# A change to a kernel

A Trainium2 kernel in raw Bass. Each change is traced through the code before it is run; then its result is given, and at the end why.

## The inputs

From the reference program:

~~~python
D_MODEL = 1024
BATCH = 1
SEQ = 1024
DEPTH = 1
MLA_HEADS = 8
MLA_Q_RANK = 384
MLA_KV_RANK = 256
MLA_NOPE = 128
MLA_ROPE = 64
MLA_V = 128
MLA_WIDTH = MLA_HEADS * MLA_V
RET_HEADS = 4
RET_QK = 256
RET_V = 512
RET_WIDTH = RET_HEADS * RET_V
RET_CHUNK = 128
ATTN_BLOCK = 128
ROPE_THETA = 10000.0
EPS = 1e-6
IN_SIZES = (MLA_Q_RANK, MLA_KV_RANK, MLA_ROPE, MLA_WIDTH,
            RET_HEADS * RET_QK, RET_HEADS * RET_QK, RET_WIDTH, RET_WIDTH,
            D_MODEL, D_MODEL)
IN_TOTAL = 384 + 256 + 64 + 1024 + 1024 + 1024 + 2048 + 2048 + 1024 + 1024
kernel_name = "hybrid_mla_retention_gated_block"
_drawn_inputs = setup_inputs
def setup_inputs(seed: int = 0) -> dict:
    key = jax.random.key(seed)
    ks = jax.random.split(key, 17)
    f32 = jnp.float32
    def w(k, shape, fan_in):
        return jax.random.normal(k, shape, f32) * (fan_in ** -0.5)
    def gain(k, shape):
        return 1.0 + 0.02 * jax.random.normal(k, shape, f32)
    x = jax.random.normal(ks[0], (BATCH, SEQ, D_MODEL), f32)
    c = jax.random.normal(ks[1], (BATCH, D_MODEL), f32)
    positions = (jnp.arange(SEQ, dtype=jnp.int32)[None, :]
                 + jax.random.randint(ks[2], (BATCH, 1), 0, 1024, dtype=jnp.int32))
    return {
        "x": x,
        "c": c,
        "positions": positions,
        "w_ada": w(ks[3], (DEPTH, D_MODEL, 3 * D_MODEL), D_MODEL),
        "b_ada": 0.02 * jax.random.normal(ks[4], (DEPTH, 3 * D_MODEL), f32),
        "g_pre": gain(ks[5], (DEPTH, D_MODEL)),
        "w_in": w(ks[6], (DEPTH, D_MODEL, IN_TOTAL), D_MODEL),
        "g_q": gain(ks[7], (DEPTH, MLA_Q_RANK)),
        "w_q_up": w(ks[8], (DEPTH, MLA_Q_RANK, MLA_HEADS * (MLA_NOPE + MLA_ROPE)), MLA_Q_RANK),
        "g_kv": gain(ks[9], (DEPTH, MLA_KV_RANK)),
        "w_kv_up": w(ks[10], (DEPTH, MLA_KV_RANK, MLA_HEADS * (MLA_NOPE + MLA_V)), MLA_KV_RANK),
        "g_ret": gain(ks[11], (DEPTH, RET_WIDTH)),
        "w_proj_mla": w(ks[12], (DEPTH, MLA_WIDTH, D_MODEL), MLA_WIDTH),
        "w_proj_ret": w(ks[13], (DEPTH, RET_WIDTH, D_MODEL), RET_WIDTH),
        "w_out": w(ks[14], (DEPTH, D_MODEL, D_MODEL), D_MODEL),
        "g_final": gain(ks[15], (D_MODEL,)),
    }
def setup_inputs(seed=0):
    import zlib
    import numpy as np
    out = dict(_drawn_inputs(seed))
    spreads = {}
    factors = {'b_ada': 2.751, 'g_pre': 4.631, 'g_q': 8.0, 'g_kv': 8.0, 'g_ret': 8.0, 'g_final': 2.849}
    for name, (base, spread) in spreads.items():
        noise = np.random.default_rng([zlib.crc32(name.encode()), seed]).standard_normal(out[name].shape)
        drawn = base * np.exp(spread * noise) if base else spread * noise
        out[name] = __import__('jax').numpy.asarray(drawn.astype(out[name].dtype))
    for name, factor in factors.items():
        out[name] = (out[name] * factor).astype(out[name].dtype)
    return out
~~~

## The kernel

This version passes the check below. Parts that the changes do not touch are left out, as marked.

~~~python
from contextlib import ExitStack
import numpy as np
import concourse.bass as bass
from concourse import mybir
F32 = mybir.dt.float32
F32R = mybir.dt.float32r
I32 = mybir.dt.int32
ALU = mybir.AluOpType
ACT = mybir.ActivationFunctionType
AX = mybir.AxisListType
P = 128
S = 1024
D = 1024
KD = D // P
NT = S // P
HALF = 512
EPS = 1e-6
Q_RANK, KV_RANK, ROPE = 384, 256, 64
KQ, KKV = Q_RANK // P, KV_RANK // P
H_MLA, NOPE, V_MLA = 8, 128, 128
SCALE = float(NOPE + ROPE) ** -0.5
H_RET, RET_QK, RET_V = 4, 256, 512
# ... lines 23 to 33 left out
KB = 1024
# ... lines 35 to 49 left out
SEQ = [("l", K_PE)] + [("l", n) for n in range(K_PE)]
# ... lines 51 to 57 left out
R_V = len(SEQ)
V_GROUPS, V_PARTS = H_RET, KD // 2
SEQ += [("r", n) for n in range(V_GROUPS * V_PARTS)]
FILL_UNITS = V_GROUPS * NT
R_MERGE = len(SEQ)
# ... lines 63 to 68 left out
QUADS = KD // 2
# ... lines 70 to 76 left out
SUM_BANKS, OTHER_BANKS = (6, 7, 5, 3), (1, 2, 4, 0)
ON_OTHER = (1, 3, 4)
# ... lines 79 to 97 stand in the diff
FORMS, FORM_SLOTS = 7, 5
FORM_AT = (24, 16, 28, 20, 32)
SUMS = 4
# ... lines 101 to 106 left out
WEIGHED_ASIDE = (3, 0, 1, 1)
CHUNKS = [1, 1, 1, 1, 2, 2, 2, 2]
BEFORE = [sum(CHUNKS[:i]) for i in range(NT + 1)]
FILL_START = 42
# ... lines 111 to 114 left out
CHUNK_STEPS = H_RET * NT
class Layer:
    def __init__(self, nc, sem, a, t, d, out, pools):
        self.nc, self.a, self.t, self.d, self.out = nc, a, t, d, out
        self.ones_r = t["ones_r"]
        def at(name, offset, shape, dt=F32):
            return nc.alloc_sbuf_tensor_at(name, shape, dt, offset=BASE + offset)
# ... lines 122 to 185 left out
        self.y_ret = [z("y_ret_stage_%d" % n, kb, [P, 4, P]) for n, kb in enumerate((36, 38, 32, 34))]
# ... lines 187 to 189 left out
        self.ret_t = [place[:, n, :] for place in (self.merge_t, late_t) for n in range(2)]
# ... lines 191 to 196 left out
        for n, (hi, lo) in enumerate(places):
            self.y_hi.append(at("y_hi_%d" % n, hi, [P, S], F32R))
            self.y_lo.append(at("y_lo_%d" % n, lo, [P, S], F32R))
            self.y_raw.append(at("y_raw_%d" % n, lo, [P, S]))
        self.t_raw, self.t_hi, self.t_lo = [], [], []
# ... lines 202 to 210 stand in the diff
        self.fifth_out = z("fifth_products", 16, [P, QUADS, HALF])
        self.second_out = z("first_and_sixth_products", 32, [P, QUADS, HALF])
# ... lines 213 to 225 left out
        stage_at = small.next
# ... lines 227 to 239 left out
                        z("v_stage_3", 96, [P, 2, HALF], F32R)]
# ... lines 241 to 248 stand in the diff
        self.silu_c = small.sb("silu_c", [P, KD])
# ... lines 250 to 258 left out
    def semaphores(self, sem):
# ... lines 260 to 267 stand in the diff
        self.squared = sem("squared")
# ... lines 269 to 290 left out
        self.w_lo_ready = sem("w_lo_ready")
# ... lines 292 to 299 stand in the diff
        self.form_summed = sem("form_product_summed")
# ... lines 301 to 307 left out
        self.split_lo_ready = sem("split_lo_ready")
# ... lines 309 to 316 stand in the diff
        self.gate_step = sem("gate_step")
        self.v_hi_ready = sem("v_hi_ready")
        self.v_lo_ready = sem("v_lo_ready")
        self.v_stored = [sem("v_stored_%d" % n) for n in range(3)]
        self.qk_loaded = [sem("qk_loaded_%d_then_t_operand_loaded_%d" % (n, n)) for n in range(2)]
        self.v_loaded = sem("v_head_loaded")
        self.head_gate_loaded = [sem("head_gate_then_second_block_loaded_%d" % n) for n in range(2)]
# ... lines 324 to 330 stand in the diff
        self.pt_lo_ready = sem("pt_lo_ready")
        self.pv_done = sem("pv_done")
        self.y_done = sem("y_done")
        self.y_stored = [sem("y_stored_%d_then_t_operand_loaded_%d" % (n, 2 + n)) for n in range(2)]
# ... lines 335 to 353 left out
        self.stats_done = sem("stats_done")
# ... lines 355 to 366 stand in the diff
        self.t_hi_ready = self.c_hi_ready
        self.t_lo_ready = self.c_lo_ready
        self.second_loaded = self.head_gate_loaded
        self.w_sums = self.form_sums
        self.ret_summed = sem("ret_product_summed")
        self.copied = self.rot_made
        self.c_full = self.h_full_ready
# ... lines 374 to 379 left out
        self.merge_step = sem("merge_step")
        self.merge_added = sem("merge_added")
# ... lines 382 to 392 left out
    def counts(self):
        self.filled = self.set_filled = 0
        self.fill_plan, self.set_plan = [], []
        done = FILL_START
# ... lines 397 to 399 left out
        for n in range(CHUNK_STEPS):
            first, between, last = 12 * max(n - 3, 0), n - 7, 16 * (n - CHUNK_STEPS + 4)
# ... lines 402 to 407 left out
        self.done, self.free, self.splits, self.store_count = {}, {}, {}, [0, 0, 0]
# ... lines 409 to 474 left out
        place = self.v_part_hi[(r - R_V) % V_PARTS] if R_V <= r < R_MERGE else self.w_hi[:, r % RING, :]
        return place[:, 0:self.weight(r)[1]]
    def lo_place(self, r):
        place = self.v_part_lo[(r - R_V) % V_PARTS] if R_V <= r < R_MERGE else self.w_lo[:, r % RING, :]
# ... lines 479 to 504 left out
        group, part = divmod(r - R_V, V_PARTS)
# ... lines 506 to 526 left out
        product, quad = divmod(u, QUADS)
# ... lines 528 to 561 left out
    def fill_product(self, m):
# ... lines 563 to 568 left out
        if pair % 4 in (0, 3):
            part, m = divmod(m, 12)
            half, m = divmod(m, 6)
            return 2 * pair + half, 2 * part + m // 3, m % 3
        half, m = divmod(m, UNIT)
        return 2 * pair + half, m // 3, m % 3
    def fill_unit_end(self, unit):
        pair, half = divmod(unit, 2)
# ... lines 577 to 589 left out
    def v_slot(self, unit):
        return 2 if unit in (1, FILL_UNITS - 1) else unit % 2
# ... lines 592 to 608 left out
    def set_units(self, step):
        done = self.units_after(self.set_plan, step)
# ... lines 611 to 627 stand in the diff
    def ret_bank(self, u):
        product, quad = divmod(u, QUADS)
        return (OTHER_BANKS if product in ON_OTHER else SUM_BANKS)[quad]
    def ret_block(self, tensor, gated):
        product, quad = divmod(gated, QUADS)
# ... lines 633 to 640 stand in the diff
# ... lines 641 to 669 left out
        for half in range(2):
# ... lines 671 to 733 left out
        for slot in range(4):
# ... lines 735 to 752 left out
        is_k, part = divmod(tile, 2)
# ... lines 754 to 844 left out
    def load_t(self, sp, unit):
        z_set, part = divmod(unit, 2 * KD)
        tile, half = divmod(part, 2)
# ... lines 848 to 852 left out
    def sync_retention(self, sp):
        d = self.d
        units = 0
        for n in range(CHUNK_STEPS):
# ... lines 857 to 870 left out
            if n + 4 < CHUNK_STEPS:
# ... lines 872 to 941 stand in the diff
        if product not in SECOND_BLOCK:
            return
        e = quad + (QUADS if product == 5 else 0)
        if e == 0:
            sp.wait_ge(self.yr_done, CHUNK_STEPS)
        elif e >= 2:
            before = QUADS * (1 if e < 6 else 5) + (e - 2) % QUADS
# ... lines 949 to 951 left out
    def load_set0(self, sp, k):
# ... lines 953 to 958 left out
        for half in range(2):
            sp.wait_ge(self.y_stored[half], 16 * 2 * (k + 1))
        sp.dma_start(self.y_raw[k][:, :], self.d["y_mla"][k]).then_inc(self.set_loaded[k], 16)
# ... lines 962 to 968 stand in the diff
            sp.wait_ge(self.merge_added, 2 * KD - 1 + gated)
        tile = (lambda n: self.d["act_t"][H_MLA + GATES + KD + n])
        sp.dma_start(self.ret_t[place].rearrange("p (a n) -> p a n", n=P), self.ret_block(tile, gated))\
            .then_inc(self.ret_t_loaded[place], 16)
    def load_out_weight(self, sp, k):
# ... lines 974 to 986 stand in the diff
# ... lines 987 to 999 left out
            if u == 13:
                for gated in range(2, T_PLACES):
# ... lines 1002 to 1008 stand in the diff
                sp.wait_ge(self.w_sums, W_SUMS_FROM + QUADS * len(SUMMED))
# ... lines 1010 to 1031 left out
        for done in self.out_stored:
# ... lines 1033 to 1037 left out
    def gpsimd(self, pool):
# ... lines 1039 to 1073 left out
        for n in range(2, CHUNK_STEPS):
            if n == 9:
                for unit in range(units, FILL_UNITS):
# ... lines 1077 to 1108 stand in the diff
        for product in SUMMED:
            for quad in range(QUADS):
# ... lines 1111 to 1113 left out
                if product in SECOND_BLOCK:
                    e = quad + (QUADS if product == 5 else 0)
                    pool.wait_ge(self.second_loaded[e % 2], SECOND_FROM + 16 * (e // 2 + 1))
                    second = self.w_second[:, e % 2, :]
# ... lines 1118 to 1121 left out
                else:
                    pool.wait_ge(self.w_lo_ready, R_RET + QUADS * (product - 1) + quad + 1)
                    first, other = (kept, raw) if product == 2 else (raw, kept)
# ... lines 1125 to 1305 left out
        for half in range(2):
# ... lines 1307 to 1313 left out
        elif n in (1, 2, 3, 6):
# ... lines 1315 to 1331 left out
        source = self.out_stage[out]
# ... lines 1333 to 1371 left out
        elif s in self.v_splits:
# ... lines 1373 to 1488 left out
    def split_set(self, act, k):
        act.wait_ge(self.set_loaded[k], 16)
        self.nc.scalar.activation(self.y_hi[k][:, :], self.y_raw[k][:, :], ACT.Copy).then_inc(self.set_hi_ready, 1)
    def high_t(self, act, product, g):
        act.wait_ge(self.t_operand_loaded[g], OPERAND_FROM[g] + 16 * (product + 1))
        place = 4 * (product % 2) + g
        self.nc.scalar.activation(self.t_hi[place][:, :, :], self.t_raw[place][:, :, :], ACT.Copy).then_inc(self.t_hi_ready, 1)
    def low_t(self, dve, product, g):
        dve.wait_ge(self.t_hi_ready, T_FROM + T_GROUPS * product + g + 1)
        place = 4 * (product % 2) + g
        self.nc.vector.tensor_tensor(self.t_lo[place][:, :, :], self.t_raw[place][:, :, :],
                                     self.t_hi[place][:, :, :].bitcast(F32), ALU.subtract).then_inc(self.t_lo_ready, 1)
    def split_out_weight(self, act, k):
        act.wait_ge(self.set_loaded[k], 32)
        self.nc.scalar.activation(self.out_hi[k][:, :], self.out_raw[k][:, :], ACT.Copy).then_inc(self.out_hi_ready, 1)
# ... lines 1504 to 1509 stand in the diff
            act.wait_ge(self.ret_summed, u + 1)
            self.split_weight(act, R_RET + u + RING)
            if product < 3:
# ... lines 1513 to 1523 stand in the diff
            if u == GATE_ROW_AT + KD:
                act.wait_ge(self.gate_step, KD)
                nc.scalar.activation(self.gate_hi[:, :], self.gate[:, :], ACT.Copy).then_inc(self.gate_step, 1)
# ... lines 1527 to 1544 left out
        product, quad = divmod(u, QUADS)
# ... lines 1546 to 1553 left out
        product, quad = divmod(u, QUADS)
# ... lines 1555 to 1564 left out
    def whole_turns(self, dve, b):
# ... lines 1566 to 1568 left out
        done = 7 * (1 - b)
# ... lines 1570 to 1576 left out
    def reduced_angles(self, dve, b):
        nc = self.nc
        ang, turns = self.ang[b][:, :], self.turns[b][:, :]
        done = 7 * (1 - b)
        for i, part in enumerate((TURN_1, TURN_2, TURN_3)):
# ... lines 1582 to 1591 left out
    def rot_products(self, dve, r):
        kind, i = SEQ[r]
        first = kind == "a"
# ... lines 1595 to 1600 left out
        for part in range(2):
# ... lines 1602 to 1606 left out
        done = 0
# ... lines 1608 to 1772 left out
        bank = self.p[:, self.form_bank(pair, (2, 3, None, 4, 1)[n - 2]), :]
        done = SUMS + 5 * pair
        second, third, fourth = self.out_stage[1:]
# ... lines 1776 to 1863 left out
    def merge_unit(self, dve, unit):
        nc = self.nc
        tile, half = divmod(unit, 2)
        gate = self.merge_t[:, unit % 2, :]
# ... lines 1868 to 1870 left out
        nc.vector.scalar_tensor_tensor(out=out, in0=gate, scalar=1.0, in1=self.p[:, self.merge_bank(unit), :],
                                       op0=ALU.add, op1=ALU.mult).then_inc(self.merge_added, 1)
    def merge_bank(self, unit):
        return 1 + unit % 2
# ... lines 1875 to 1904 stand in the diff
        if n:
            dve.wait_ge(self.masked, 3 * n)
        first, second = (p[:, self.inner_bank(n), part * P:part * P + P] for part in range(2))
        nc.vector.tensor_tensor(self.inner[:, :], first, self.t["causal_kq"][:, :], ALU.mult).then_inc(self.masked, 1)
# ... lines 1909 to 1917 left out
    def vector_retention(self, dve):
        nc, p, t = self.nc, self.p, self.t
        units = 0
        for n in range(CHUNK_STEPS):
# ... lines 1922 to 1943 left out
            if m < NT - 1:
                for half in range(2):
                    dve.wait_ge(self.r_hi_ready, 2 * self.states_before(n) + half + 1)
                    nc.vector.tensor_tensor(self.r_lo[:, half, :], p[:, 6 + half, :], self.r_hi[:, half, :].bitcast(F32),
                                            ALU.subtract).then_inc(self.r_lo_ready, 1)
# ... lines 1949 to 1951 left out
# ... lines 1952 to 1962 stand in the diff
# ... lines 1963 to 1966 left out
            if n in MERGE_SPLIT:
                self.lower_weight(dve, R_MERGE + MERGE_SPLIT.index(n))
            for k in SET0_SPLIT.get(n, ()):
# ... lines 1970 to 1975 stand in the diff
    def lower_set(self, dve, k):
        dve.wait_ge(self.set_hi_ready, k + 1)
        self.nc.vector.tensor_tensor(self.y_lo[k][:, :], self.y_raw[k][:, :], self.y_hi[k][:, :].bitcast(F32),
                                     ALU.subtract).then_inc(self.set_lo_ready, 1)
    def lower_out_weight(self, dve, k):
        dve.wait_ge(self.out_hi_ready, k + 1)
        self.nc.vector.tensor_tensor(self.out_lo[k][:, :], self.out_raw[k][:, :], self.out_hi[k][:, :].bitcast(F32),
                                     ALU.subtract).then_inc(self.out_lo_ready, 1)
    def weigh_gate(self, dve, k):
# ... lines 1985 to 1992 stand in the diff
        dve.wait_ge(self.gate_step, k)
        nc.vector.scalar_tensor_tensor(out=self.gate[:, :], in0=self.gate_w[:, k % 2, :], scalar=self.silu_c[:, k:k + 1],
                                       in1=self.gate[:, :], op0=ALU.mult, op1=ALU.add).then_inc(self.gate_step, 1)
    def vector_output(self, dve):
        nc, p = self.nc, self.p
        for u in range(RET_UNITS):
# ... lines 1999 to 2006 left out
            elif u == GATE_ROW_AT + KD:
                dve.wait_ge(self.gate_step, KD + 1)
                nc.vector.tensor_tensor(self.gate_lo[:, :], self.gate[:, :], self.gate_hi[:, :].bitcast(F32), ALU.subtract)\
                    .then_inc(self.gate_step, 1)
# ... lines 2011 to 2017 stand in the diff
                dve.wait_ge(self.gate_step, KD + 4)
                nc.vector.tensor_scalar(self.gate[:, :], self.gate[:, :], 0.5, None, ALU.mult)\
# ... lines 2020 to 2182 left out
        even, odd = (slice(e, KD, 2) for e in range(2))
        low, high = slice(0, HALF), slice(HALF, S)
        sums = [(self.h_sum_hi[n], self.h_sum_lo[n]) for n in range(SUMS)]
# ... lines 2186 to 2219 left out
        i, slot = SEQ[r][1], r % RING
# ... lines 2221 to 2441 left out
    def ret_products(self, pe, u):
# ... lines 2443 to 2449 stand in the diff
                         (self.i_lo_ready, CHUNK_STEPS))[max(quad - 1, 0)])
# ... lines 2451 to 2468 stand in the diff
            last = self.nc.tensor.matmul(out, self.w_lo[:, slot, cut], x_hi, start=False, stop=k == KD - 1,
                                         skip_group_check=True)
        last.then_inc(self.ret_summed, 1)
    def tensor_merge(self, pe):
# ... lines 2473 to 2480 stand in the diff
                    last = self.nc.tensor.matmul(out, self.ones_r[:, :], self.gate_lo[:, cut], start=False, stop=True)
                last.then_inc(self.row_sums, 1)
            self.ret_products(pe, u)
    def tensor_output(self, pe):
        nc, p = self.nc, self.p
        def products(n, half, k):
# ... lines 2487 to 2490 left out
            nc.tensor.matmul(out, high, self.out_hi[k][:, cut], start=(k == 0), stop=False)
# ... lines 2492 to 2497 stand in the diff
            for n in range(2):
                for half in range(2):
                    last = products(n, half, k)
                    if k == KD - 1:
# ... lines 2502 to 2508 stand in the diff
                if n >= 4:
# ... lines 2510 to 2513 left out
def build(nc, a, out):
    with ExitStack() as ctx:
        def sem(name):
            return ctx.enter_context(nc.semaphore(name))
        def scratch(name, shape, dt=F32):
            return nc.dram_tensor(name, shape, dt, kind="Internal").ap()
        d = {
# ... lines 2521 to 2526 left out
            "qr_hl": scratch("qr_hl", (2, 2, P, 2, S)),
            "v_hl": scratch("v_hl", (H_MLA // 2, P, NT, 4 * V_MLA)),
# ... lines 2529 to 2535 stand in the diff
            "arena": arena,
# ... lines 2537 to 2559 left out
def shape_constants():
# ... lines 2561 to 2571 left out
    later = f[None, :] > f[:, None]
# ... lines 2573 to 2577 left out
def kernel(**inputs):
# ... lines 2579 to 2589 left out
    w_ret = inputs["w_proj_ret"][0]
# ... lines 2591 to 2602 left out
    arrays = {
# ... lines 2604 to 2613 left out
        .reshape(PAIRS, 2, P, KD // 2, 2, P).transpose(0, 2, 1, 4, 3, 5).reshape(PAIRS, P, 2, D),
# ... lines 2615 to 2621 stand in the diff
        "w_out": inputs["w_out"][0].reshape(KD, P, D),
# ... lines 2623 to 2635 left out
~~~

## The check

Each version is built for the chip and then run in the instruction-level simulator with its race detector on. The run must end, and the outputs must be finite and agree with the reference within bounds. A version can fail by a data race, a semaphore race, a deadlock, NaN or inf, wrong values, a read of memory that it has not written, or a refusal by the build. The simulator fills memory that was never written with NaN and refuses most reads of bytes that still belong to an earlier tile.

## Change 1, to the kernel above

~~~diff
--- before.py
+++ after.py
@@ -79,19 +79,20 @@
 GATED = (3, 4, 5, 6)
 T_PLACES = 4
 T_GROUPS = 4
-YR_FROM, HALF_FROM, HALF_STORED_FROM, SECOND_FROM = 16, 64, (208, 192), 64
+YR_FROM, SECOND_FROM = 16, 64
 OPERAND_FROM, T_FROM, W_SUMS_FROM, COPIED_FROM = (384, 384, 256, 256), 5, 100, 8
-C_FULL_FROM, FOURTH_FROM, RET_T_FROM = KD, 64, (16 * KD, 16 * KD, 64, 64)
+C_FULL_FROM, RET_T_FROM = KD, (16 * KD, 16 * KD, 64, 64)
+PAIR_CHUNKS = NT // 2
 GROUPS_SPLIT = ((0, 1), (2,), (3,), ())
 GATE_ROW_AT, GATE_ROW_UNIT = 4, 24
-OUT_SPLIT = {18: (0,), 23: (1,), 25: (2, 3), 26: (4, 5), 27: (6, 7)}
+OUT_SPLIT = {15: (0,), 23: (1,), 25: (2, 3), 26: (4, 5), 27: (6, 7)}
 OUT_ORDER = (1, 3, 5, 7, 0, 2, 4, 6)
 SEQ += [("s", u) for u in range(RET_UNITS)]
 R_END = len(SEQ)
 R_LAST_V = SEQ.index(("v", 3))
 OUT_BANKS = [(1, 2), (4, 0), (6, 7), (5, 3)]
-T_LOAD = {29: (0, 1), 30: (2, 3)}
-T_SPLIT = {30: (0, 1), 31: (2, 3)}
+T_LOAD = {29: (0, 1), 30: (2,)}
+T_SPLIT = {30: (0, 1), 31: (2,)}
 FILL_BANKS = (2, 1, 3)
 GATE_PAIRS = ACT_TILES // 2
 PAIRS = GATE_PAIRS + (4 * H_RET - RAW) // 2
@@ -202,9 +203,9 @@
         for slot in range(2):
             for g in range(T_GROUPS):
                 hi, lo = places[4 * slot + g]
-                self.t_hi.append(at("t_hi_%d_%d" % (slot, g), hi, [P, 2, HALF], F32R))
-                self.t_lo.append(at("t_lo_%d_%d" % (slot, g), lo, [P, 2, HALF], F32R))
-                self.t_raw.append(at("t_raw_%d_%d" % (slot, g), lo, [P, 2, HALF]))
+                self.t_hi.append(at("t_hi_%d_%d" % (slot, g), hi, [P, PAIR_CHUNKS, 2 * P], F32R))
+                self.t_lo.append(at("t_lo_%d_%d" % (slot, g), lo, [P, PAIR_CHUNKS, 2 * P], F32R))
+                self.t_raw.append(at("t_raw_%d_%d" % (slot, g), lo, [P, PAIR_CHUNKS, 2 * P]))
         self.w_second = z("w_second", 56, [P, 2, D])
         self.w_kept = z("w_kept_sum", 40, [P, QUADS, D])
         self.first_out = z("first_products", 24, [P, QUADS, HALF])
@@ -241,8 +242,6 @@
         self.raw_stage = [nc.alloc_sbuf_tensor_at("raw_stage_0", [P, S], F32, offset=stage_at),
                           z("raw_stage_1", 24, [P, S]), z("raw_stage_2", 28, [P, S])]
         self.gate = nc.alloc_sbuf_tensor_at("gate_row", [P, D], F32, offset=stage_at)
-        self.half_sum = [nc.alloc_sbuf_tensor_at("half_sum_%d" % n, [P, 4, P], F32, offset=stage_at + 2 * n * KB)
-                         for n in range(2)]
         self.gate_lo = nc.alloc_sbuf_tensor_at("gate_row_lo", [P, D], F32R, offset=stage_at)
         self.mod = small.sb("mod", [P, 16])
         self.ss, self.root, self.rstd = (small.sb(n, [P, NT]) for n in ("x_sumsq", "x_root", "x_rstd"))
@@ -260,8 +259,8 @@
         self.cols_loaded = sem("cols_and_consts_loaded")
         self.ident_loaded = sem("ident_loaded")
         self.ones_ready = sem("ones_ready")
-        self.x_loaded = [sem("x_pair_loaded_then_y_ret_stored_0_%d" % n) for n in range(4)]
-        self.ada_loaded = [sem("ada_loaded_then_y_ret_stored_1_%d" % n) for n in range(4)]
+        self.x_loaded = [sem("x_pair_loaded_%d_then_%s_%d_stored" % (n, ("y_ret_even", "y_ret_odd")[n // 2], n % 2)) for n in range(4)]
+        self.ada_loaded = [sem("ada_loaded_%d_then_sums_%s_%d_stored" % (n, ("1_2", "3_4")[n // 2], n % 2)) for n in range(4)]
         self.late_loaded = sem("late_consts_and_mla_tables_loaded")
         self.pos_loaded = sem("positions_loaded")
         self.silu_ready = sem("silu_c_and_first_shares_ready")
@@ -292,8 +291,7 @@
         self.summed = sem("tile_summed")
         self.evicted = sem("half_tile_evicted")
         self.stored = [sem("half_tile_stored_%d" % n) for n in range(4)]
-        self.pair_loaded = [sem("w_pair_even_loaded_then_half_sum_2_stored"),
-                            sem("w_pair_odd_loaded_then_half_sum_3_stored")]
+        self.pair_loaded = [sem("w_pair_even_loaded"), sem("w_pair_odd_loaded")]
         self.form_sums = sem("w_form_sums_then_ret_weight_sums")
         self.form_hi = sem("form_hi_ready")
         self.form_lo = sem("form_lo_ready")
@@ -309,8 +307,7 @@
         self.rot_made = sem("rot_products_then_first_and_fifth_products_copied")
         self.rot_added = sem("rot_added")
         self.split_stored = [sem("split_stored_%d" % n) for n in range(3)]
-        self.v_up_stored = [sem("v_up_stored_%d_then_%s" % (n, later)) for n, later in
-                            enumerate(("first_half_loaded", "other_half_loaded", "half_sum_1_stored"))]
+        self.v_up_stored = [sem("v_up_stored_%d" % n) for n in range(3)]
         self.raw_stored = sem("raw_tile_stored")
         self.upv_summed = sem("upv_summed")
         self.gate_w_loaded = [sem("gate_w_even_loaded"), sem("gate_w_odd_loaded")]
@@ -324,7 +321,7 @@
         self.score_done = sem("score_done")
         self.neg_done = sem("neg_max_done")
         self.exp_done = sem("exp_done_then_ret_gate_3_loaded")
-        self.recip_done = sem("recip_done_then_half_sum_4_stored")
+        self.recip_done = sem("recip_done")
         self.prob_done = sem("prob_done_then_ret_gate_2_loaded")
         self.turned = sem("prob_turned")
         self.pt_hi_ready = sem("pt_hi_ready")
@@ -355,12 +352,9 @@
         self.ret_normed = sem("ret_normed")
         self.out_turned = sem("out_turned")
         self.yr_done = sem("y_ret_done")
-        self.yr_stored = [self.x_loaded, self.ada_loaded]
-        self.half_loaded = self.v_up_stored[:2]
-        self.half_stored = self.pair_loaded
+        self.y_even_stored, self.y_odd_stored = self.x_loaded[:2], self.x_loaded[2:]
+        self.sums_12_stored, self.sums_34_stored = self.ada_loaded[:2], self.ada_loaded[2:]
         self.t_sums_done = sem("token_sums_done")
-        self.t_sum_stored = self.v_up_stored[2]
-        self.fourth_stored = self.recip_done
         self.set_loaded = [sem("set_or_out_w_tile_loaded_%d" % n) for n in range(KD)]
         self.set0_free = sem("set_0_free")
         self.t_operand_loaded = self.qk_loaded + self.y_stored
@@ -611,17 +605,10 @@
         return 0 if done < 2 else done if done == 2 * KD else min(done, 2 * KD - 2)
     def units_after(self, plan, step):
         return plan[min(step, len(plan) - 1)] // UNIT if step >= 0 else 0
-    def t_sums_before(self, k):
-        return sum(3 if n // NT % 2 else 1 for n in range(1, k, 2))
-    def other_sums(self, k):
-        return sum(n // NT % 2 for n in range(1, k, 2))
-    def first_sums_stored(self, k):
-        odd_head = k // NT % 2
-        done = sum(n // NT % 2 == odd_head for n in range(1, k + 1, 2))
-        return (self.fourth_stored, FOURTH_FROM + 16 * done) if odd_head else (self.t_sum_stored, HALF_FROM + 16 * done)
-    def yr_stored_by(self, n):
-        h, m = divmod(n, NT)
-        return self.yr_stored[h % 2][n % 4], YR_FROM + 16 * (2 * (h // 2) + m // 4 + 1)
+    def store_done(self, which, k):
+        return which[k // 2 % 2], YR_FROM + 16 * (k // 4 + 1)
+    def stored_until(self, which, k):
+        return [self.store_done(which, n) for n in (k - 2, k)]
     def gated_unit(self, u):
         product, quad = divmod(u, QUADS)
         return QUADS * GATED.index(product) + quad if product in GATED else None
@@ -633,8 +620,11 @@
         tile, odd = 2 * quad + product // 2, 1 - product % 2
         return tensor(tile).rearrange("p (a e n) -> p a e n", e=2, n=P)[:, :, odd, :]
     def t_source(self, product):
-        quads, sums = self.d["y_quads"], self.d["t_sums"]
-        return (quads[0, 0], sums[0], sums[1], quads[1, 1], quads[1, 0], sums[2], sums[3])[product]
+        tensor, half, stored = (("y_even", 0, self.y_even_stored), ("sums_12", 0, self.sums_12_stored),
+                                ("sums_12", 1, self.sums_12_stored), ("y_odd", 0, self.y_odd_stored),
+                                ("y_even", 1, self.y_even_stored), ("sums_34", 0, self.sums_34_stored),
+                                ("sums_34", 1, self.sums_34_stored))[product]
+        return self.d[tensor][:, :, :, 2 * P * half:2 * P * (half + 1)], stored
     def m_hi_at(self, k, n):
         if k % 2 == 0:
             return self.m_hi_even[:, k // 2, n * P:(n + 1) * P]
@@ -872,70 +862,42 @@
                 self.load_qk_chunk(sp, n + 4)
             h, m = divmod(n, NT)
             if n % 2 and n >= 3:
-                self.store_first_sums(sp, n - 2)
-                self.store_other_sum(sp, n - 2)
-            if n % 2 and h % 2:
-                self.load_first_half(sp, n)
-            if n % 2 == 0 and n and (n - 1) // NT % 2:
-                self.load_other_half(sp, n - 1)
-            if n == CHUNK_STEPS - 1:
-                for g in range(T_GROUPS - 1):
-                    self.load_t_operand(sp, 1, g)
-            sp.wait_ge(self.yr_done, n + 1)
-            sp.dma_start(self.chunk_of(d["y_quads"][h % 2, m % 2], n), self.y_ret[n % 4][:, :, :])\
-                .then_inc(self.yr_stored[h % 2][n % 4], 16)
+                if n == CHUNK_STEPS - 1:
+                    self.load_t_operand(sp, 0, T_GROUPS - 1, n - 1)
+                    for g in range(T_GROUPS - 1):
+                        self.load_t_operand(sp, 1, g, n - 4)
+                self.store_sums(sp, n - 2)
+            self.store_y(sp, n)
             if n + 3 < CHUNK_STEPS:
                 self.load_gate_chunk(sp, n + 3)
             for g in T_LOAD.get(n, ()):
-                self.load_t_operand(sp, 0, g)
-    def chunk_of(self, rows, n):
-        h, m = divmod(n, NT)
-        return rows[4 * (h // 2):4 * (h // 2) + 4].rearrange("a p n -> p a n")[:, :, m // 2 * P:(m // 2 + 1) * P]
-    def store_first_sums(self, sp, k):
-        odd_head = k // NT % 2
-        before = self.t_sums_before(k)
-        if odd_head:
-            sp.wait_ge(self.t_sums_done, before + 1)
-            sp.dma_start(self.chunk_of(self.d["t_sums"][1], k), self.half_sum[0][:, :, :]).then_inc(self.half_stored[0], 16)
-        sp.wait_ge(self.t_sums_done, before + (2 if odd_head else 1))
-        sp.dma_start(self.chunk_of(self.d["t_sums"][3 if odd_head else 0], k), self.y_ret[(k - 1) % 4][:, :, :])\
-            .then_inc(self.first_sums_stored(k)[0], 16)
-    def store_other_sum(self, sp, k):
-        if k // NT % 2:
-            sp.wait_ge(self.t_sums_done, self.t_sums_before(k) + 3)
-            sp.dma_start(self.chunk_of(self.d["t_sums"][2], k), self.half_sum[1][:, :, :]).then_inc(self.half_stored[1], 16)
-    def load_first_half(self, sp, k):
-        if k == NT + 1:
-            sp.wait_ge(self.v_stored[0], 16 * sum(self.v_slot(unit) == 0 for unit in range(FILL_UNITS)))
+                self.load_t_operand(sp, 0, g, n - 1)
+    def store_y(self, sp, n):
+        h, c = n // NT, n % NT // 2
+        sp.wait_ge(self.yr_done, n + 1)
+        if n % 2 == 0:
+            sp.dma_start(self.d["y_even"][h, c], self.y_ret[n % 4][:, :, :].rearrange("p a n -> p (a n)"))\
+                .then_inc(self.store_done(self.y_even_stored, n)[0], 16)
         else:
-            sp.wait_ge(self.half_stored[0], HALF_STORED_FROM[0] + 16 * self.other_sums(k))
-        sp.wait_ge(*self.first_sums_stored(k // NT * NT - 1))
-        sp.dma_start(self.half_sum[0][:, :, :], self.chunk_of(self.d["t_sums"][0], k)).then_inc(self.half_loaded[0], 16)
-    def load_other_half(self, sp, k):
-        if k > NT + 1:
-            sp.wait_ge(self.half_stored[1], HALF_STORED_FROM[1] + 16 * self.other_sums(k))
-        sp.wait_ge(*self.yr_stored_by(self.last_in_slot(k)))
-        sp.dma_start(self.half_sum[1][:, :, :], self.chunk_of(self.d["y_quads"][0, 1], k)).then_inc(self.half_loaded[1], 16)
-    def last_in_slot(self, k):
-        return k - k % NT - NT + 4 + k % 4
-    def load_t_operand(self, sp, product, g):
+            sp.dma_start(self.d["y_odd"][h, c], self.y_ret[n % 4][:, 2:4, :].rearrange("p a n -> p (a n)"))\
+                .then_inc(self.store_done(self.y_odd_stored, n)[0], 16)
+    def store_sums(self, sp, k):
+        h, c = k // NT, k % NT // 2
+        for done, tensor, which, slot in ((2, "sums_12", self.sums_12_stored, k % 4), (4, "sums_34", self.sums_34_stored, (k - 1) % 4)):
+            sp.wait_ge(self.t_sums_done, 4 * (k // 2) + done)
+            sp.dma_start(self.d[tensor][h, c], self.y_ret[slot][:, :, :].rearrange("p a n -> p (a n)"))\
+                .then_inc(self.store_done(which, k)[0], 16)
+    def load_t_operand(self, sp, product, g, last=CHUNK_STEPS - 1):
+        source, stored = self.t_source(product)
         if product < 2:
             k = 4 * product + g
             sp.wait_ge(*((self.set0_free, k + 1) if k < KD - 1 else (self.merge_summed, 2 * KD)))
         else:
             sp.wait_ge(self.ret_summed, QUADS * (product - 1))
-        if g == 0:
-            if product in (0, 3, 4):
-                last = (CHUNK_STEPS - NT if product == 0 else CHUNK_STEPS) - (1 if product == 3 else 2)
-                for n in (last - 2, last):
-                    sp.wait_ge(*self.yr_stored_by(n))
-            elif product in (1, 6):
-                sp.wait_ge(*self.first_sums_stored(CHUNK_STEPS - 1 - (NT if product == 1 else 0)))
-            else:
-                half = 0 if product == 2 else 1
-                sp.wait_ge(self.half_stored[half], HALF_STORED_FROM[half] + 16 * CHUNK_STEPS // 4)
-        sp.dma_start(self.t_raw[4 * (product % 2) + g][:, :, :],
-                     self.t_source(product)[2 * g:2 * g + 2].rearrange("k p n -> p k n"))\
+        if g in (0, T_GROUPS - 1):
+            for done in self.stored_until(stored, last):
+                sp.wait_ge(*done)
+        sp.dma_start(self.t_raw[4 * (product % 2) + g][:, :, :], source[g].rearrange("c p n -> p c n"))\
             .then_inc(self.t_operand_loaded[g], 16)
     def load_second(self, sp, u):
         product, quad = divmod(u, QUADS)
@@ -962,7 +924,7 @@
     def load_ret_t(self, sp, gated):
         place = gated % T_PLACES
         if gated >= T_PLACES:
-            sp.wait_ge(self.merge_added, 2 * KD + gated - T_PLACES + 1)
+            sp.wait_ge(self.merge_step, gated - T_PLACES + 1)
         elif gated >= 2:
             sp.wait_ge(self.gate_step, KD)
         else:
@@ -974,13 +936,11 @@
         sp.dma_start(self.out_raw[k][:, :], self.a["w_out"][k]).then_inc(self.set_loaded[k], 16)
     def sync_output(self, sp):
         a, d = self.a, self.d
-        self.load_other_half(sp, CHUNK_STEPS - 1)
         self.load_weight(sp, R_RET + RING)
-        self.load_t_operand(sp, 1, T_GROUPS - 1)
-        self.store_first_sums(sp, CHUNK_STEPS - 1)
         self.load_weight(sp, R_RET + RING + 1)
         self.load_second(sp, QUADS)
-        self.store_other_sum(sp, CHUNK_STEPS - 1)
+        self.store_sums(sp, CHUNK_STEPS - 1)
+        self.load_t_operand(sp, 1, T_GROUPS - 1)
         for u in range(1, RET_UNITS):
             self.load_weight(sp, R_RET + u + RING + 1)
             self.load_second(sp, u + RING + 1)
@@ -1002,7 +962,7 @@
                     self.load_ret_t(sp, gated)
             elif T_PLACES <= u - 11 < 2 * KD:
                 self.load_ret_t(sp, u - 11)
-            if u == 17:
+            if u == 13:
                 sp.wait_ge(self.c_full, C_FULL_FROM + QUADS)
                 self.load_out_weight(sp, 0)
             elif u == 21:
@@ -1077,32 +1037,24 @@
                     self.store_fill(pool, unit)
             self.rotate_chunk(pool, n)
             if n >= 4 and n % 2 == 0:
-                self.first_sums(pool, n - 3)
-            elif n >= 5:
-                self.other_sum(pool, n - 4)
+                self.token_sums(pool, n - 3)
         for k in (CHUNK_STEPS - 3, CHUNK_STEPS - 1):
-            self.first_sums(pool, k)
-            self.other_sum(pool, k)
+            self.token_sums(pool, k)
         self.gpsimd_output(pool)
-    def first_sums(self, pool, k):
+    def token_sums(self, pool, k):
         nc = self.nc
-        before = self.t_sums_before(k)
-        even, odd = self.y_ret[(k - 1) % 4][:, :, :], self.y_ret[k % 4][:, :, :]
+        before = 4 * (k // 2)
+        even, odd = self.y_ret[(k - 1) % 4], self.y_ret[k % 4]
+        b11, b21, b12, b22 = even[:, 0:2, :], even[:, 2:4, :], odd[:, 0:2, :], odd[:, 2:4, :]
         pool.wait_ge(self.yr_done, k + 1)
-        pool.wait_ge(*self.yr_stored_by(k - 1))
-        if k // NT % 2 == 0:
-            nc.gpsimd.tensor_tensor(even, odd, even, ALU.subtract).then_inc(self.t_sums_done, 1)
-            return
-        half = self.half_sum[0][:, :, :]
-        pool.wait_ge(self.half_loaded[0], HALF_FROM + 16 * (self.other_sums(k) + 1))
-        nc.gpsimd.tensor_tensor(half, odd, half, ALU.subtract).then_inc(self.t_sums_done, 1)
+        nc.gpsimd.tensor_tensor(b12, b12, b11, ALU.subtract).then_inc(self.t_sums_done, 1)
         pool.wait_ge(self.t_sums_done, before + 1)
-        nc.gpsimd.tensor_tensor(even, even, half, ALU.subtract).then_inc(self.t_sums_done, 1)
-    def other_sum(self, pool, k):
-        if k // NT % 2:
-            half = self.half_sum[1][:, :, :]
-            pool.wait_ge(self.half_loaded[1], HALF_FROM + 16 * (self.other_sums(k) + 1))
-            self.nc.gpsimd.tensor_tensor(half, self.y_ret[k % 4][:, :, :], half, ALU.subtract).then_inc(self.t_sums_done, 1)
+        pool.wait_ge(*self.store_done(self.y_odd_stored, k))
+        nc.gpsimd.tensor_tensor(b22, b22, b12, ALU.subtract).then_inc(self.t_sums_done, 1)
+        pool.wait_ge(self.t_sums_done, before + 2)
+        pool.wait_ge(*self.store_done(self.y_even_stored, k - 1))
+        nc.gpsimd.tensor_tensor(b11, b22, b11, ALU.subtract).then_inc(self.t_sums_done, 1)
+        nc.gpsimd.tensor_tensor(b21, b21, b22, ALU.subtract).then_inc(self.t_sums_done, 1)
     def gpsimd_output(self, pool):
         nc = self.nc
         pool.wait_ge(self.yr_done, CHUNK_STEPS)
@@ -1504,6 +1456,7 @@
     def scalar_output(self, act):
         nc, p = self.nc, self.p
         consts = self.t["consts"]
+        self.high_t(act, 0, T_GROUPS - 1)
         self.split_weight(act, R_RET + RING - 1)
         for u in range(RET_UNITS):
             product, quad = divmod(u, QUADS)
@@ -1513,11 +1466,15 @@
                 if u == 0:
                     act.wait_ge(self.yr_done, CHUNK_STEPS)
                 elif u == 2 * QUADS:
-                    for n in range(CHUNK_STEPS - 4, CHUNK_STEPS):
-                        act.wait_ge(*self.yr_stored_by(n))
-                    act.wait_ge(*self.first_sums_stored(CHUNK_STEPS - 1))
+                    for which in (self.y_odd_stored, self.sums_12_stored, self.sums_34_stored):
+                        for done in self.stored_until(which, CHUNK_STEPS - 1):
+                            act.wait_ge(*done)
                 copy = (self.first_out, self.fifth_out, self.second_out)[product]
                 nc.scalar.activation(copy[:, quad, :], p[:, self.ret_bank(u), :], ACT.Copy).then_inc(self.copied, 1)
+            if 0 <= u - 3 * QUADS - 1 < QUADS:
+                back = u - 3 * QUADS - 1
+                act.wait_ge(self.merge_added, 2 * KD + back + 1)
+                nc.scalar.activation(p[:, OTHER_BANKS[back], :], self.first_out[:, back, :], ACT.Copy).then_inc(self.copied, 1)
             if product < RET_PRODUCTS - 1:
                 for g in GROUPS_SPLIT[quad]:
                     self.high_t(act, product + 1, g)
@@ -1875,30 +1832,27 @@
     def ret_outputs(self, dve, u):
         nc = self.nc
         product, quad = divmod(u, QUADS)
-        if product < 3:
+        if product < 2:
             return
-        bank = self.p[:, self.ret_bank(u), :]
-        first, fifth, second = (x[:, quad, :] for x in (self.first_out, self.fifth_out, self.second_out))
+        bank, other = self.p[:, self.ret_bank(u), :], self.p[:, OTHER_BANKS[quad], :]
+        if product == 2:
+            dve.wait_ge(self.copied, COPIED_FROM + 2 * QUADS + quad + 1)
+            nc.vector.tensor_tensor(other, other, self.second_out[:, quad, :], ALU.add).then_inc(self.c_full, 1)
+            return
         dve.wait_ge(self.ret_summed, u + 1)
-        if product < 5:
-            dve.wait_ge(self.copied, COPIED_FROM + (2 * QUADS if product == 3 else 0) + quad + 1)
-            nc.vector.tensor_tensor(bank, bank, second if product == 3 else first, ALU.add).then_inc(self.c_full, 1)
-        elif product == 5:
+        if product == 5:
             dve.wait_ge(self.copied, COPIED_FROM + QUADS + quad + 1)
-            nc.vector.tensor_tensor(fifth, bank, fifth, ALU.add).then_inc(self.c_full, 1)
-        if product < 6:
-            dve.wait_ge(self.c_full, C_FULL_FROM + self.gated_unit(u) + 1)
-        self.add_gated(dve, u, fifth if product == 5 else bank)
-    def add_gated(self, dve, u, block):
+            nc.vector.tensor_tensor(other, bank, self.fifth_out[:, quad, :], ALU.add).then_inc(self.c_full, 1)
+            dve.wait_ge(self.c_full, C_FULL_FROM + QUADS + quad + 1)
+            bank = other
         gated = self.gated_unit(u)
         place = gated % T_PLACES
-        gate = self.ret_t[place]
         dve.wait_ge(self.ret_t_loaded[place], RET_T_FROM[place] + 16 * (gated // T_PLACES + 1))
-        self.nc.vector.scalar_tensor_tensor(out=gate, in0=gate, scalar=1.0, in1=block, op0=ALU.add, op1=ALU.mult)\
+        nc.vector.scalar_tensor_tensor(out=bank, in0=self.ret_t[place], scalar=1.0, in1=bank, op0=ALU.add, op1=ALU.mult)\
             .then_inc(self.merge_step, 1)
         dve.wait_ge(self.merge_step, gated + 1)
         out = self.ret_block(lambda n: self.merged[n][:, :], gated)
-        self.nc.vector.tensor_tensor(out, out, gate.rearrange("p (a n) -> p a n", n=P), ALU.add).then_inc(self.merge_added, 1)
+        nc.vector.tensor_tensor(out, out, bank.rearrange("p (a n) -> p a n", n=P), ALU.add).then_inc(self.merge_added, 1)
     def low_chunk(self, dve, n):
         nc, p = self.nc, self.p
         dve.wait_ge(self.inner_done, n + 1)
@@ -1952,11 +1906,8 @@
             dve.wait_ge(self.gc_loaded[n % 3], 16 * (n // 3 + 1))
             if n in (2, 3):
                 dve.wait_ge(self.v_stored[1], 16 * sum(self.v_slot(unit) == 1 for unit in range(FILL_UNITS)))
-            elif n >= 4 and n % 2:
-                dve.wait_ge(*self.yr_stored_by(n - 4))
-                dve.wait_ge(self.t_sums_done, self.t_sums_before(n - 2))
             elif n >= 4:
-                dve.wait_ge(*self.first_sums_stored(n - 3))
+                dve.wait_ge(*(self.store_done(self.sums_12_stored, n - 4) if n % 2 else self.store_done(self.sums_34_stored, n - 3)))
             nc.vector.tensor_tensor(self.y_ret[n % 4][:, :, :], p[:, 0, :].rearrange("p (a n) -> p a n", n=P),
                                     self.gate_chunk[:, n % 3, :, :], ALU.mult).then_inc(self.yr_done, 1)
             if n + 2 < CHUNK_STEPS:
@@ -1970,6 +1921,7 @@
                 self.lower_set(dve, k)
             for g in T_SPLIT.get(n, ()):
                 self.low_t(dve, 0, g)
+        self.low_t(dve, 0, T_GROUPS - 1)
         for unit in range(units, 2 * KD):
             self.merge_unit(dve, unit)
         self.lower_weight(dve, R_MERGE + KD - 1 + RING)
@@ -1985,8 +1937,6 @@
         nc = self.nc
         dve.wait_ge(self.gate_w_loaded[k % 2], 16 * (k // 2 + 1))
         if k == 0:
-            for done, before in zip(self.half_stored, HALF_STORED_FROM):
-                dve.wait_ge(done, before + 16 * CHUNK_STEPS // 4)
             nc.vector.tensor_scalar(self.gate[:, :], self.gate_w[:, 0, :], self.silu_c[:, 0:1], None, ALU.mult)\
                 .then_inc(self.gate_step, 1)
             return
@@ -2011,7 +1961,7 @@
             elif u == GATE_ROW_UNIT:
                 dve.wait_ge(self.row_sums, 7)
                 dve.wait_ge(self.rows_loaded, 16)
-                for half, bank in enumerate(OTHER_BANKS[2:]):
+                for half, bank in enumerate(OTHER_BANKS[:2]):
                     cut = slice(half * HALF, (half + 1) * HALF)
                     nc.vector.tensor_tensor(self.gate[:, cut], p[:, bank, :], self.b_gate[:, cut], ALU.add)\
                         .then_inc(self.gate_step, 1)
@@ -2443,7 +2393,7 @@
         product, quad = divmod(u, QUADS)
         slot = (R_RET + u) % RING
         out = self.p[:, self.ret_bank(u), :]
-        fresh = product in (0, 1, 4)
+        fresh = product < 2
         pe.wait_ge(self.w_lo_ready, R_RET + u + 1)
         if product == 0:
             pe.wait_ge(*((self.r_lo_ready, 2 * self.states_before(CHUNK_STEPS)), (self.k_lo_ready, CHUNK_STEPS),
@@ -2451,18 +2401,22 @@
         elif product == 1:
             pe.wait_ge(*((self.merge_added, 2 * KD - 1), (self.merge_added, 2 * KD), (self.ret_normed, CHUNK_STEPS),
                          (self.yr_done, CHUNK_STEPS))[quad])
-        elif product in (2, 3, 5):
-            pe.wait_ge(self.copied, COPIED_FROM + QUADS * (0, 1, 2)[(2, 3, 5).index(product)] + quad + 1)
+        elif product == 2:
+            pe.wait_ge(self.copied, COPIED_FROM + quad + 1)
+        elif product == 3:
+            pe.wait_ge(self.c_full, C_FULL_FROM + quad + 1)
         elif product == 4:
-            pe.wait_ge(self.merge_step, quad + 1)
+            pe.wait_ge(self.copied, COPIED_FROM + 3 * QUADS + quad + 1)
+        elif product == 5:
+            pe.wait_ge(self.copied, COPIED_FROM + 2 * QUADS + quad + 1)
         else:
-            pe.wait_ge(self.c_full, C_FULL_FROM + 2 * QUADS + quad + 1)
+            pe.wait_ge(self.c_full, C_FULL_FROM + QUADS + quad + 1)
         for k in range(KD):
             g, part = divmod(k, 2)
             if quad == 0 and part == 0:
                 pe.wait_ge(self.t_lo_ready, T_FROM + T_GROUPS * product + g + 1)
             place, cut = T_GROUPS * (product % 2) + g, slice(k * P, (k + 1) * P)
-            x_hi, x_lo = self.t_hi[place][:, part, :], self.t_lo[place][:, part, :]
+            x_hi, x_lo = (x[place][:, :, part * P:(part + 1) * P] for x in (self.t_hi, self.t_lo))
             self.nc.tensor.matmul(out, self.w_hi[:, slot, cut], x_hi, start=fresh and k == 0, stop=False,
                                   skip_group_check=True)
             self.nc.tensor.matmul(out, self.w_hi[:, slot, cut], x_lo, start=False, stop=False, skip_group_check=True)
@@ -2473,8 +2427,8 @@
         for u in range(RET_UNITS):
             if u == GATE_ROW_UNIT:
                 pe.wait_ge(self.gate_step, KD + 2)
-                pe.wait_ge(self.merge_step, 2 * QUADS)
-                for half, bank in enumerate(OTHER_BANKS[2:]):
+                pe.wait_ge(self.merge_added, 2 * KD + 2 * QUADS + 2)
+                for half, bank in enumerate(OTHER_BANKS[:2]):
                     cut = slice(half * HALF, (half + 1) * HALF)
                     out = self.p[:, bank, :]
                     self.nc.tensor.matmul(out, self.ones_r[:, :], self.gate_hi[:, cut], start=True, stop=False)
@@ -2492,6 +2446,7 @@
             nc.tensor.matmul(out, high, self.out_lo[k][:, cut], start=False, stop=False)
             return nc.tensor.matmul(out, low, self.out_hi[k][:, cut], start=False, stop=(k == KD - 1))
         pe.wait_ge(self.gate_step, KD + 4)
+        pe.wait_ge(self.merge_added, 2 * KD + 3 * QUADS)
         for k in range(KD):
             pe.wait_ge(self.m_lo_ready, k // 2 + 1 + (QUADS if k % 2 else 0))
             pe.wait_ge(self.out_lo_ready, k + 1)
@@ -2502,7 +2457,7 @@
                         last.then_inc(self.out_summed, 1)
         for n in range(2, NT):
             if n < 4:
-                pe.wait_ge(self.merge_step, 3 * QUADS + 2 * (n - 1))
+                pe.wait_ge(self.merge_added, 2 * KD + 3 * QUADS + 2 * (n - 1))
             if n == NT // 2:
                 pe.wait_ge(self.m_lo_ready, 3 * QUADS)
             for half in range(2):
@@ -2529,7 +2484,9 @@
             "qk": scratch("qk_chunks", (H_RET, NT, P, 4 * P)),
             "k_rope": scratch("k_rope", (P, 2, S)),
             "y_mla": scratch("y_mla", (H_MLA, P, S)),
-            "y_quads": scratch("y_quads", (2, 2, KD, P, HALF)), "t_sums": scratch("t_sums", (4, KD, P, HALF)),
+            "y_even": scratch("y_even", (H_RET, PAIR_CHUNKS, P, 4 * P)), "y_odd": scratch("y_odd", (H_RET, PAIR_CHUNKS, P, 2 * P)),
+            "sums_12": scratch("sums_12", (H_RET, PAIR_CHUNKS, P, 4 * P)),
+            "sums_34": scratch("sums_34", (H_RET, PAIR_CHUNKS, P, 4 * P)),
         }
         arena = Arena(nc, 0)
         t = {
@@ -2615,7 +2572,7 @@
         "w_dense": np.concatenate([
             tiles(np.concatenate([w_in[:, :640], k_pe, k_pe, turned[:, paired:]], axis=1)),
             w_v, tiles(inputs["w_proj_mla"][0])]),
-        "w_ret": w_ret.reshape(2, 2, 4, P, QUADS, 2, P).transpose(4, 5, 1, 3, 0, 2, 6).reshape(4 * QUADS, P, D),
+        "w_ret": w_ret.reshape(H_RET, 2, 2, P, QUADS, 2, P).transpose(4, 5, 1, 3, 0, 2, 6).reshape(4 * QUADS, P, D),
         "w_q_up": tiles(np.concatenate([w_q[:, :, :NOPE].reshape(Q_RANK, -1)] + q_rope, axis=1)),
         "w_k_up": tiles(w_kv[:, :, :NOPE].reshape(KV_RANK, -1)),
         "w_v_up": w_kv_v,
~~~

### Trace

**1. Hunks in order.**
- Constants: `HALF_FROM`, `FOURTH_FROM` go; `PAIR_CHUNKS` = 4; `OUT_SPLIT` key 18→15; `T_LOAD`/`T_SPLIT` drop group 3.
- `t_hi/t_lo/t_raw`: `[P,2,512]`→`[P,4,256]`, still 4 KiB; `half_sum` removed.
- Semaphores: `x_loaded` becomes `y_even_stored`/`y_odd_stored`, `ada_loaded` becomes `sums_12_stored`/`sums_34_stored`; `store_done`, `stored_until` added.
- `t_source`: new DRAM tensors.
- `sync_retention`: `store_y`, `store_sums`, `load_t_operand(last)`.
- `load_ret_t` waits on `merge_step`; `sync_output` reordered; out weight 0 at u 13.
- GpSimd: `token_sums`, four in-place subtractions in `y_ret`.
- `scalar_output`: late `high_t(0,3)`, new waits at u 8, copies of `first_out` into `OTHER_BANKS`.
- `ret_outputs`: sums and gating in PSUM.
- `vector_retention`: new slot waits, late `low_t(0,3)`; `weigh_gate` loses its `half_stored` waits.
- Gate row moves to `OTHER_BANKS[:2]`; `ret_products` has `fresh = product < 2` and new waits; `tensor_output` waits on `merge_added`.
- Scratch tensors; `w_ret` reshape.

**2. Store counts.** `store_done` gives index `k // 2 % 2`, value `16 + 16*(k // 4 + 1)`. Even n = 0, 2, 4, 30: index 0, 1, 0, 1, values 32, 32, 48, 144. Odd k = 1, 3, 5, 31 gives the same list. Each semaphore is tied to one `y_ret` slot. The store for n+4 waits on `yr_done`, which follows the DVE wait on the sums store. That store follows `t_sums_done`, which follows the Pool wait on the earlier store. One DMA is in flight per semaphore.

**3. `token_sums(k)`.** Increments are 4 per pair; `before` = 0, 4, 60 for k = 1, 3, 31.
- `b12 -= b11` writes `odd[:, 0:2]`; the `y_odd` store reads only `[:, 2:4]`.
- `b22` is overwritten after `y_odd_stored`, `b11` and `b21` after `y_even_stored`.
- The third instruction overwrites `b11`, which the first read; the `before + 1` wait orders it.
- The fourth reads `b22`, finished at `before + 2`.

`store_sums` waits for 2 and 4. The `sums_12` DMA reading the odd slot overlaps only reads of `b22`.

**4. Slot reuse on DVE.** Even n waits on `sums_34` of n−3, which sends slot (n−4)%4 after all four instructions. Odd n waits only on `sums_12` of n−4, that is `t_sums_done` ≥ before+2. Can instructions three and four still read `b22`? DVE passed step n−1 earlier, which waited on `sums_34` of (n−1)−3 = n−4. For n = 5: step 4 waited on `sums_34(1)`. That wait closes it.

**5. Cycles.** DVE n = 4 needs `store_sums(1)`. SP issues it at n = 3, before `store_y(3)`, needing Pool `token_sums(1)`, run at Pool n = 4. It needs `yr_done` ≥ 2 and stores 0 and 1, already issued. The old code had the same positions, and the body of `rotate_chunk` is left out.
At SP n = 31, `load_t_operand(0, 3, 30)` needs `y_even` stores 28 and 30, issued. `load_t_operand(1, 0, 27)` needs `sums_12` 25 and 27, issued at n = 27 and 29. In `sync_output`, `store_sums(31)` precedes `load_t_operand(1, 3)`.

**6. DRAM reads.** `source[g]` is head g, steps 8g..8g+7.
- At n = 29, g = 0 waits for stores 26 and 28, covering heads 0–2; g = 1, 2 follow on SP.
- Product 1 with last 27 covers heads 0–2; g = 3 waits for 29 and 31.
- Products 0 and 4 share `y_even_stored`. With last = 31 the values equal those of 28 and 30: index 0 and 1, value 144.

`y_odd[..., 0:256]` is the full width. `t_operand_loaded[3]` still sees product 0, then 1, each gated by `set0_free` or `merge_summed`; with `OPERAND_FROM[3]` product 1's load is far later. `high_t` order stays 0,1,2,3, so `T_FROM + g + 1` holds.

**7. Values.** Rows i split the head's 512 features in halves; columns are even/odd chunk. T1 = B12−B11, T2 = B22−T1, T3 = B22−B12+… in detail: instruction three gives T2−B11, which would be wrong for Winograd's form.

**8. Correction of step 7.** The old code computed `t_sums[0]` = B12−B11, `t_sums[1]` = B22−`t_sums[0]`, `t_sums[3]` = B21−`t_sums[1]`, and `t_sums[2]` = `y_ret[k]` − `y_quads[0,1]` = B22−B12. New: `b12` = T1, `b22` = T2 = B22−B12+B11, `b11` = T2−B11 = B22−B12, `b21` = B21−T2. So T2−B11 is exactly the old third sum. The `t_source` order B11, T1, T2, B22, B21, T3, T4 matches the old tuple. Contraction tile k = 2g+part is head g, sub-tile part of half i. The new `w_ret` reshape `(H, 2, 2, P, ...)` keeps axis 1 as i and makes k = (axis 0, axis 2) = (h, part). Columns run (c, token) as before.

**9. PSUM chain per quad.** S = `SUM_BANKS[quad]`, O = `OTHER_BANKS[quad]`.
- Product 0 starts S; ACT copies `first` = P0.
- Product 1 starts O; `fifth` = P1.
- Product 2 adds on S; `second` = P0+P2.
- DVE at u 8–11: O += `second`. It waits for `copied` ≥ 8+8+quad+1, which also covers the P1 copy out of O. Product 3 waits on `c_full` KD+quad+1. O = P1+second+P3, as in the old code.
- DVE gates O and adds it to `merged` (`merge_added` 17–20). ACT at u 13–16 waits on these, writes `first` into O, `copied` 21–24. Product 4 waits 8+12+quad+1.
- Product 5 waits for the `second` copy; DVE writes O = S + `fifth`. O's product 4 result was read by an earlier DVE add; DVE queue order and the intervening `merge_step` waits separate them. Product 6 waits on `c_full` KD+4+quad+1.

Does product 4 add to the ACT seed? The Trainium skill, PSUM — Partial Sum Buffer, states that engine writes leave the written-bits alone and a non-start matmul adds where they are set. O's bits were set across 512 columns by products 1 and 3. No start matmul hits banks 1, 2, 4, 0 before u 24. The seed is kept. Each DVE instruction has one PSUM input.

**10. Gate row and output.** At u 24, banks 1 and 2 are restarted after `merge_added` ≥ 16+8+2, product 5 quads 0 and 1. Banks 4 and 0 are freed at 16+12, the new `tensor_output` wait. Banks 6, 7 need 30 and banks 5, 3 need 32. `load_ret_t` waits on `merge_step`, the last reader of `ret_t`.

**11. Moved and removed waits.** At u 13, `c_full` ≥ KD+4 now means the product 2 additions finished, the last reads of `second_out`. SP has passed `ret_summed` ≥ 8 or more. The placement of `out_raw[0]` and `out_hi[0]` is left out. The `half_stored` waits in `weigh_gate` guarded `half_sum`, now gone. `second_out` at 32 KiB overlaps `y_ret`; u 8 waits for `y_odd` and both sums stores, and `sums_34(31)` implies `y_even(30)`.

**12. Forecast.** No printed line shows a fault. The riskiest new access is the ACT seed into `OTHER_BANKS`, closed by the `merge_added` wait before it and the `copied` wait in product 4. The earlier out-weight split rests on omitted placement. A pass is expected.

Verdict before the run: it passes the check (chance of passing: 72 in 100).

### Result

The version failed with a semaphore race.

~~~text
SemaphoreRace: Activation (I-4905) waits for semaphore $193 y_stored_0_then_t_operand_loaded_2 >= 272, which can be met by SP (I-1320) (incremented it to 272) and also by SP (I-1332) (incremented it to 288): on hardware the wait may pass after either.
~~~

## Trying a fix

The message concerns `t_operand_loaded[2]`. Activation waits for 272 = 256 + 16, `high_t(act, 0, 2)`. SP's first increment, to 272, is `load_t_operand(0, 2)` at n = 30; its second, to 288, is `load_t_operand(1, 2)` at n = 31. Between them stand a wait for 7 on `set0_free` and waits for stores issued before the first load. None shows that load complete, or Activation past its wait. The old code stored the sums of chunk 29 first, and `load_first_half` waited for that store, issued after the product 0 loads; likely this gave the order. The hunk removes it and moves `store_sums` below the loads. The repair tried here orders product 1's increment after product 0's. A wait on the same semaphore in `load_t_operand` does this for all four groups; moving `store_sums` alone adds no completion wait.

~~~diff
--- before.py
+++ after.py
@@ -893,4 +893,6 @@
             k = 4 * product + g
             sp.wait_ge(*((self.set0_free, k + 1) if k < KD - 1 else (self.merge_summed, 2 * KD)))
+            if product == 1:
+                sp.wait_ge(self.t_operand_loaded[g], OPERAND_FROM[g] + 16)
         else:
             sp.wait_ge(self.ret_summed, QUADS * (product - 1))
~~~

SP now sees all sixteen increments of a group's product 0 load before it issues product 1's, so Activation's wait for 272 can be met only by the first load. Every awaited load stands earlier in SP's program, group 3's included, so the new waits add no cycle. Counts and memory stay unchanged. What remains is a second fault hidden behind this one, in the PSUM chain, the early out weight or the reused store semaphores; a pass is more likely. Chance of passing: 77 in 100.

The patched version passed the check.

The run confirms that the added wait removes the race and that no second fault was behind it; the patched version was not run on a chip. The patch cures the fault. SP's later stores now also stand behind the landing of the product 0 loads. A wait for `t_hi_ready` at `T_FROM + g + 1` in the same place would put product 1's increment behind Activation's wait instead; it was not run, and the lines that place the first three groups' splits in Activation's loop are left out, so that it adds no cycle is not shown. What ordered the old code remains a guess; no run tested it.

## Why change 1 failed

The deciding rule is in the Trainium skill, DMA: Bandwidth & Descriptors: with two DMAs in flight on one semaphore, the later one's increments can fill the count before the earlier data has all landed. A chip could therefore copy a partly stale operand. It is enough that the later increments follow those which the wait counts; they need not also follow the consumer's wait.

The trace in hindsight. Step 6 looked at one of four semaphores: "`t_operand_loaded[3]` still sees product 0, then 1, each gated by `set0_free` or `merge_summed`". It took those waits to order the increments. They are chosen by the destination buffer, their own increments are left out, and "far later" is timing, not order. Group 2 was never counted.

Step 5 visited the loads at n = 31 for deadlock only. It did not ask which waits had stood in front of them before the change, and step 11's list of removed waits missed this as well.

The printed `T_LOAD`, the loop over `range(T_GROUPS - 1)` and the shared `.then_inc(self.t_operand_loaded[g], 16)` were enough to raise the question. Step 12's "No printed line shows a fault" was therefore false. Step 2's "One DMA is in flight per semaphore" covered only the stores. Step 7's claim that T2−B11 would be wrong was false, and step 8 withdrew it. The passing run bears out the forecast's trust in the PSUM seed, the risk that step 12 weighed highest.

To carry over. When a change moves a DMA on its queue, or removes a wait in front of it, and that DMA shares a completion semaphore with an earlier load, check every index of the semaphore for a wait that puts the later issue behind the earlier load's completion or behind the consumer's wait. A wait that frees the destination buffer does not by itself do this where the two loads go to different buffers.
